# A change to a kernel

A Trainium2 kernel in raw Bass. Each change is traced through the code before it is run; then its result is given, and at the end why.

## The inputs

From the reference program:

~~~python
D_MODEL = 1024
BATCH = 1
SEQ = 512
DEPTH = 1
GDN_HEADS = 8
GDN_DK = 128
GDN_DV = 128
GDN_CONV = 4
GDN_CHUNK = 64
DSA_HEADS = 8
DSA_KV_HEADS = 2
DSA_DH = 128
IDX_HEADS = 8
IDX_DIM = 64
TOPK_MAX = 256
Q_BLOCK = 128
D_FF = 2816
FFN_CONV = 3
EPS = 1e-6
GDN_QK_W = GDN_HEADS * GDN_DK
GDN_V_W = GDN_HEADS * GDN_DV
GDN_CONV_CH = 2 * GDN_QK_W + GDN_V_W
DSA_Q_W = DSA_HEADS * DSA_DH
DSA_KV_W = DSA_KV_HEADS * DSA_DH
IDX_Q_W = IDX_HEADS * IDX_DIM
IN_SPLITS = (GDN_CONV_CH, GDN_V_W, GDN_HEADS, GDN_HEADS,
             DSA_Q_W, DSA_KV_W, DSA_KV_W, IDX_Q_W, IDX_DIM, IDX_HEADS,
             D_MODEL, D_MODEL)
N_IN = GDN_CONV_CH + GDN_V_W + 2 * GDN_HEADS + DSA_Q_W + 2 * DSA_KV_W + IDX_Q_W + IDX_DIM + IDX_HEADS + 2 * D_MODEL
DEPTH_2 = 2
N_A = DEPTH_2 // 2
N_B = DEPTH_2 - N_A
RMS_EPS = 1e-6
FOX_HEADS = 16
FOX_HEAD_DIM = D_MODEL // FOX_HEADS
FOX_WIDTH = FOX_HEADS * FOX_HEAD_DIM
MLA_HEADS = 16
MLA_NOPE = 64
MLA_ROPE = 32
MLA_V = 64
def setup_inputs(seed=0):
    out = dict(first_inputs(seed))
    for name, value in second_inputs(seed + 1).items():
        if name != "x":
            out[name + "_2"] = value
    return out
def setup_inputs(seed=0):
    import zlib
    import numpy as np
    out = dict(_drawn_inputs(seed))
    spreads = {}
    factors = {'gdn_norm_g': 6.115,
     'idx_k_norm_g': 5.148,
     'branch_gate_b': 8.0,
     'norm2_g': 3.099,
     'ffn_conv_b': 2.92,
     'attn_norm_2': 4.992,
     'ffn_norm_2': 2.843,
     'kv_norm_2': 8.0,
     'ckv_norm_2': 8.0,
     'cq_norm_2': 8.0,
     'final_norm_2': 2.79}
    for name, (base, spread) in spreads.items():
        noise = np.random.default_rng([zlib.crc32(name.encode()), seed]).standard_normal(out[name].shape)
        drawn = base * np.exp(spread * noise) if base else spread * noise
        out[name] = __import__('jax').numpy.asarray(drawn.astype(out[name].dtype))
    for name, factor in factors.items():
        out[name] = (out[name] * factor).astype(out[name].dtype)
    return out
~~~

## The kernel

This version passes the check below. Parts that the changes do not touch are left out, as marked.

~~~python
from contextlib import ExitStack
import numpy as np
import concourse.bass as bass
from concourse import mybir
F32 = mybir.dt.float32
F32R = mybir.dt.float32r
BF16 = mybir.dt.bfloat16
I32 = mybir.dt.int32
ACT = mybir.ActivationFunctionType
ALU = mybir.AluOpType
AX = mybir.AxisListType.X
P = 128
# ... lines 13 to 15 left out
DT = D // P
# ... lines 17 to 29 left out
SEGS = [("misc", 1, 8), ("gk", 8, 8), ("gq", 8, 8), ("gv", 8, 8), ("zga", 16, 8),
        ("idx", 5, 8), ("dkv", 4, 8), ("dqs", 8, 8), ("gb", 8, 8), ("wout", 8, 8),
        ("c0up", 16, 8), ("c0dn", 8, 8), ("c1up", 16, 8), ("c1dn", 8, 8), ("c2up", 12, 8), ("c2dn", 8, 6),
        ("fv0", 4, 8), ("ff", 1, 8), ("fv1", 4, 8), ("fqk", 16, 8), ("fo", 8, 8),
# ... lines 34 to 36 left out
BASE, KT, CNT = {}, {}, {}
_n = 0
for _name, _c, _k in SEGS:
    BASE[_name], CNT[_name], KT[_name] = _n, _c, _k
    _n += _c
PANELS = _n
KT_OF = [k for _, c, k in SEGS for _ in range(c)]
# ... lines 44 to 59 left out
ORDER = [("norm1", "norm", 0), ("ikn", "norm", 0), ("gb", "y", 8), ("wout", "sq", 8), ("norm2", "norm", 0),
         ("c", "y", FT), ("c2dn", "sq", 16), ("final1", "norm", 0), ("an0", "norm", 0),
         ("foxo", "ya", 8), ("fo", "sq", 8), ("fn0", "norm", 0), ("s", "y", FT), ("s2dn", "sq", 8),
         ("kvn", "norm", 0), ("an1", "norm", 0), ("ckvsq", "sq", 2), ("ckvn", "norm", 0), ("cqsq", "sq", 6),
         ("cqn", "norm", 0), ("mlao", "ya", 8), ("mo", "sq", 8), ("fn1", "norm", 0), ("m", "y", FT),
         ("m2dn", "sq", 8), ("final2", "norm", 0)]
XR, YR, YH, SQ, NROW, NTMP, NHI = {}, {}, {}, {}, {}, {}, {}
SQ_END = {}
_x = _y = _yh = _sq = _row = _tmp = _hi = 0
for _name, _kind, _c in ORDER:
    XR[_name], YR[_name], YH[_name], SQ[_name] = _x, _y, _yh, _sq
# ... lines 71 to 86 left out
def build(nc, I, out):
    with ExitStack() as ctx:
# ... lines 89 to 93 left out
        xh, xl = sb("xh", [P, DT, T], F32R), sb("xl", [P, DT, T], F32R)
        yh = sb("yh", [P, DT, T], F32R)
        yh_at = nc.sbuf_base - 4 * DT * T
        yl = sb("yl", [P, DT, T], F32R)
# ... lines 98 to 155 left out
        gate_silu, prod_done, yh_done = sem("gate_silu"), sem("products_gated"), sem("y_hi")
        s_out = sem("stored")
        block = ctx.enter_context(nc.Block())
        def wait(eng, s, v, base=0):
            if isinstance(v, int) and v <= 0:
                return
            eng.wait_ge(s, v + base if base else v)
# ... lines 163 to 165 left out
        def each_panel(eng, seg, step):
            base, cnt = BASE[seg], CNT[seg]
# ... lines 168 to 170 left out
        def load(sp, seg, after=None):
            kt, base = KT[seg], BASE[seg]
# ... lines 173 to 179 left out
        def split_hi(act, n, half, par, kt):
            act.wait_ge(w_raw[par], (half + 1) * 16)
            cols = slice(0, kt * P)
            if n in PARTED:
                act.wait_ge(p_mm, PARTED.index(n) + 1)
                act.activation(wh[:, par, 0:CUT * P], raw[:, par, 0:CUT * P], ACT.Copy).then_inc(p_hi, 1)
                cols = slice(CUT * P, kt * P)
            wait(act, mm_done, n - 1)
            act.activation(wh[:, par, cols], raw[:, par, cols], ACT.Copy).then_inc(w_hi, 1)
        def split_lo(dve, n, half, par, kt):
            dve.wait_ge(w_hi, n + 1)
            cols = slice(CUT * P if n in PARTED else 0, kt * P)
            dve.tensor_tensor(wl[:, par, cols], raw[:, par, cols], wh[:, par, cols].bitcast(F32),
                              ALU.subtract).then_inc(w_lo, 1)
        PARTED = [BASE[name] + 2 for name in ("wout", "fo", "mo")]
# ... lines 195 to 201 left out
        def split_part_lo(dve, n):
# ... lines 203 to 205 left out
            dve.tensor_tensor(wl[:, n % 2, cols], raw[:, n % 2, cols], wh[:, n % 2, cols].bitcast(F32), ALU.subtract)\
                .then_inc(p_lo, 1)
        def split_and(eng, split, seg, post, post_first=False):
            base = BASE[seg]
            def step(n, t, q, r):
                par = (base + r) % 2
                if split is split_lo and n + 2 in PARTED:
# ... lines 213 to 217 left out
                elif n + 2 < PANELS:
                    split(eng, n + 2, (n + 2) // 2, par, KT_OF[n + 2])
# ... lines 220 to 222 left out
        def products(pe, seg, hi, lo, tile0=0, ready=None, between=None, first=0):
            kt, base = KT[seg], BASE[seg]
# ... lines 225 to 243 left out
        def first_panels(eng, seg, step):
            for t in range(2):
                step(BASE[seg] + t, t, 0, t)
        def split_first(eng, split, seg, post):
            def step(n, t, q, r):
                split(eng, n + 2, (n + 2) // 2, n % 2, KT_OF[n + 2])
# ... lines 250 to 252 left out
        def products_first(pe, seg, hi, lo, tile0=0, ready=None):
            def step(n, t, q, r):
                for k in range(KT[seg]):
                    if ready is not None and t == 0:
                        pe.wait_ge(ready[0], ready[1] + k + 1)
                    slice_k(pe, n, n % 2, k, KT[seg], hi, lo, tile0)
            first_panels(pe, seg, step)
        def slice_k(pe, n, par, k, kt, hi, lo, tile0, free=None):
            weights_ready(pe, n, k)
            if k == 0:
                wait(pe, out_free, n - 1 if free is None else free)
            w, x, bank = B(k), tile0 + k, pb[par]
            pe.matmul(bank[:, :], wh[:, par, w], hi[:, x, :], start=(k == 0), stop=False)
            pe.matmul(bank[:, :], wh[:, par, w], lo[:, x, :], start=False, stop=False)
            last = pe.matmul(bank[:, :], wl[:, par, w], hi[:, x, :], start=False, stop=(k == kt - 1))
            if k == kt - 1:
                last.then_inc(mm_done, 1)
            elif k == CUT - 1 and n + 2 in PARTED:
                last.then_inc(p_mm, 1)
# ... lines 272 to 300 left out
        def norm_pool(pool, name):
# ... lines 302 to 305 left out
            if dst != "h":
                hi, lo, rdy = (xh, xl, x_ready) if dst == "x" else (yh, yl, y_ready)
                t0 = 2 if name == "cqn" else 0
                for t in range(cnt):
                    pool.wait_ge(n_hi, NHI[name] + t + 1)
                    pool.tensor_tensor(lo[:, t0 + t, :], tmpb[:, t % 2, :], hi[:, t0 + t, :].bitcast(F32),
                                       ALU.subtract).then_inc(rdy, 1)
# ... lines 313 to 333 left out
        def norm_act(act, name):
            cnt, dst, own = NORMS[name]
            hi = xh if dst == "x" else yh
# ... lines 337 to 340 left out
        def late_place(name):
            hi, lo, rdy, base = (xh, xl, x_ready, XR) if NORMS[name][1] == "x" else (yh, yl, y_ready, YR)
# ... lines 343 to 346 left out
        def late_lo(dve, name, t, src, gain=None):
# ... lines 348 to 352 left out
            dve.scalar_tensor_tensor(out=tile_of(lo, tt), in0=src, scalar=V(gain or name, t),
                                     in1=tile_of(hi, tt).bitcast(F32), op0=ALU.mult, op1=ALU.subtract).then_inc(rdy, 1)
# ... lines 355 to 430 left out
        def hidden_dve(dve, l, ch, norm=None):
# ... lines 432 to 455 left out
            split_and(dve, split_lo, f"{l}{ch}up", post, True)
        def hidden_act(act, l, ch):
            first, cnt = PAIRS[ch]
            def product_hi(q):
                act.wait_ge(prod_done, q + (HIDDEN_BEFORE[l] + first + 1))
                act.activation(tile_of(yh, q), pr, ACT.Copy).then_inc(yh_done, 1)
# ... lines 462 to 473 left out
            split_and(act, split_hi, f"{l}{ch}up", post)
            product_hi(cnt - 1)
        def hidden_pool(pool, l, ch):
            first, cnt = PAIRS[ch]
            def body(q):
                pool.wait_ge(yh_done, q + (YH[l] + first + 1))
                pool.tensor_tensor(tile_of(yl, q), pr, tile_of(yh, q).bitcast(F32), ALU.subtract).then_inc(y_ready, 1)
# ... lines 481 to 513 left out
        ZGA = BASE["zga"]
# ... lines 515 to 522 left out
        def solve(dve, a, b):
            for j in range(a, b):
# ... lines 525 to 530 left out
                m = dve.tensor_tensor(rest, rest, pr, ALU.subtract)
# ... lines 532 to 571 left out
        def conv_pe(pe):
            for m in range(ZGA + ALONE):
                for k in range(8):
                    if m == 0:
                        pe.wait_ge(x_ready, XR["norm1"] + k + 1)
                    slice_k(pe, m, m % 2, k, 8, xh, xl, 0)
# ... lines 578 to 632 left out
        def conv_act(act):
            for m in range(ZGA + ALONE):
                split_hi(act, m + 2, (m + 2) // 2, m % 2, 8)
# ... lines 636 to 714 left out
        def conv_dve(dve):
            for m in range(ZGA + ALONE):
# ... lines 717 to 720 left out
                split_lo(dve, m + 2, (m + 2) // 2, m % 2, 8)
# ... lines 722 to 729 left out
                if m == 2:
                    dve.wait_ge(g_mis, 3)
                    dve.scalar_tensor_tensor(out=misc[RB, :], in0=ra[RB, :], scalar=0.0, in1=rb_[RB, :], op0=ALU.min,
                                             op1=ALU.subtract)
# ... lines 734 to 749 left out
                if m == 10:
                    dve.wait_ge(g_ln, 1)
                    lk, c1 = three(ss[:, 0, :]), three(cc[:, 0, :])
                    dve.scalar_tensor_tensor(out=bj, in0=lk, scalar=-0.5, in1=gcol, op0=ALU.mult, op1=ALU.subtract)
# ... lines 754 to 762 left out
                if m in (11, 19):
                    dve.wait_ge(g_rh, 1 + (m == 19))
                    at = 2 * (m == 19)
                    dve.tensor_tensor(rowsR[0:8, at + 1, :], pb[6][0:8, :], rowsR[0:8, at, :].bitcast(F32), ALU.subtract)\
# ... lines 767 to 801 left out
        def pair_fill(pe, i, slot):
            lengths = SLOTS[pair_panels(i)]
            first = sum(lengths[:slot])
            for x in range(first, first + lengths[slot]):
                n = PAIR0[i] + x // 8
                slice_k(pe, n, n % 2, x % 8, 8, xh, xl, 0)
# ... lines 808 to 908 left out
        def gdn_act(act):
            def gate(n):
                split_hi(act, n + 2, n // 2 + 1, n % 2, 8)
# ... lines 912 to 945 left out
        def gdn_dve(dve):
            def gate(n):
                split_lo(dve, n + 2, n // 2 + 1, n % 2, 8)
                gate_dve(dve, n)
            for i in range(GITER):
# ... lines 951 to 953 left out
                for lv, l in enumerate(LV):
                    for s in range(2):
# ... lines 956 to 958 left out
                        dve.tensor_tensor(odd, odd, packed(b[1][:, 0:256], l), ALU.subtract).then_inc(g_tu, 1)
# ... lines 960 to 1002 left out
        IDX = BASE["idx"]
        DKV, DQS, GB = BASE["dkv"], BASE["dqs"], BASE["gb"]
# ... lines 1005 to 1010 left out
        d_vt, d_vr, d_vh, d_vl, d_s, d_m, d_e, d_n, d_pt, d_th, d_tl, d_o, d_y = (
            sem("att_" + n) for n in "v_turned v_raw v_hi v_lo logits maxima exps normalised turned turned_hi "
# ... lines 1013 to 1022 left out
        def index_pe(pe):
# ... lines 1024 to 1030 left out
            for p in range(17):
# ... lines 1032 to 1034 left out
                for k in range(8):
# ... lines 1036 to 1043 left out
                    slice_k(pe, n, n % 2, k, 8, xh, xl, 0)
# ... lines 1045 to 1057 left out
        def index_act(act):
            for p in range(17):
# ... lines 1060 to 1075 left out
                split_hi(act, n + 2, (n + 2) // 2, n % 2, 8)
# ... lines 1077 to 1088 left out
        def index_pool(pool):
# ... lines 1090 to 1096 left out
            for p in range(5, 17 + GBF):
                n = IDX + p
                split_lo(pool, n + 2, (n + 2) // 2, n % 2, 8)
# ... lines 1100 to 1105 left out
                if p == 13:
                    for g in range(2):
                        pool.wait_ge(d_vr, g + 1)
                        pool.wait_ge(d_vh, g + 1)
                        pool.tensor_tensor(vD[:, 1, :, B(g)], blk(vraw[g]), vD[:, 0, :, B(g)].bitcast(F32), ALU.subtract)\
                            .then_inc(d_vl, 1)
        def index_dve(dve):
            for p in range(7):
                n = IDX + p
                if p == 1:
                    dve.wait_ge(i_mean, 1)
                    dve.tensor_tensor(xc, DS[:, 16, :], pb[4][:, :], ALU.subtract).then_inc(i_key, 1)
# ... lines 1118 to 1124 left out
                if p == 3:
                    for half in range(2):
                        rows = slice(64 * half, 64 * half + 64)
                        dve.wait_ge(i_kh, half + 1)
                        dve.tensor_tensor(ikl[rows, half, :], ikn[rows, :], ikh[rows, half, :].bitcast(F32), ALU.subtract)\
# ... lines 1130 to 1141 left out
                if p < 5:
                    split_lo(dve, n + 2, (n + 2) // 2, n % 2, 8)
                if 1 <= p < 5:
# ... lines 1145 to 1147 left out
                    dve.tensor_tensor(iql[:, p - 1, :], pb[n % 2][:, :], iqh[:, p - 1, :].bitcast(F32), ALU.subtract)\
# ... lines 1149 to 1177 left out
        def dsa_pe(pe):
            def panel_slices(some):
                for t, k in some:
                    n = GB + t
                    if t < 8:
                        slice_k(pe, n, n % 2, k, 8, xh, xl, 0)
                    else:
                        pe.wait_ge(y_ready, YR["gb"] + k + 1)
                        slice_k(pe, n, n % 2, k, 8, yh, yl, 0)
# ... lines 1187 to 1246 left out
        def dsa_act(act):
            for h_ in range(-1, 9):
                p, c = dsa_p[(h_ + 1) % 2], (h_ + 1) % 2
                def exps(j):
                    act.wait_ge(d_m, 3 * h_ + 4 + j)
                    for i in GROUPS[j]:
                        at, col_ = p[:, POFF[i]:POFF[i] + (i + 1) * P], slice(COL[i], COL[i] + 1)
                        m = act.activation(at, at, ACT.Exp, bias=dm[:, c, col_], scale=-1.0, accum_out=ds_[:, c, col_])
                    m.then_inc(d_e, 1)
# ... lines 1256 to 1259 left out
                if h_ + 1 < 8:
                    exps(0)
# ... lines 1262 to 1265 left out
                if h_ + 1 < 8:
                    exps(1)
                    exps(2)
                if 0 <= h_ < 8:
                    turned(2)
                if h_ >= 1:
                    act.wait_ge(gate_mul, h_)
                    act.activation(yh[:, h_ - 1, :], sgb[h_ - 1], ACT.Copy).then_inc(yh_done, 1)
                    act.dma_start(h[:, h_ - 1, :], I["x"][h_ - 1]).then_inc(s_xt[h_ - 1], 16)
                if h_ in DDONE:
                    t = DDONE[h_]
                    split_hi(act, GB + t + 2, (GB + t + 2) // 2, (GB + t) % 2, 8)
                    gb_gate(act, t)
        def dsa_dve(dve):
            for h_ in range(-1, 9):
                p, c = dsa_p[(h_ + 1) % 2], (h_ + 1) % 2
                def low(t):
                    bank, c0, w = TURNED[t]
                    dve.wait_ge(d_th, 3 * h_ + t + 1)
                    dve.tensor_tensor(pTd[:, 1, c0:c0 + w], bank, pTd[:, 0, c0:c0 + w].bitcast(F32), ALU.subtract)\
# ... lines 1286 to 1320 left out
        def dsa_pool(pool):
            for h_ in range(0, 10):
                if h_ - 1 in DDONE:
                    n = GB + DDONE[h_ - 1] + 2
                    pool.wait_ge(w_lo, n)
                    split_lo(pool, n, n // 2, n % 2, 8)
                if h_ >= 2:
                    t = h_ - 2
                    pool.wait_ge(yh_done, t + 1)
                    pool.tensor_tensor(yl[:, t, :], sgb[t], yh[:, t, :].bitcast(F32), ALU.subtract).then_inc(y_ready, 1)
# ... lines 1331 to 1336 left out
        h_qk, h_ql, h_kb = (sem("fox_" + n) for n in "qk_hi q_lo kb".split())
# ... lines 1338 to 1348 left out
        def decay_dve(dve, step):
            if step == 0:
                dve.wait_ge(out_free, BASE["ff"] + 1)
# ... lines 1352 to 1357 left out
            if step == 2:
                dve.wait_ge(f_2, 2)
                dve.drain()
                dve.tensor_tensor(frow2[R16, :], frow[R16, :], frow2[R16, :], ALU.subtract)
# ... lines 1362 to 1366 left out
                dve.scalar_tensor_tensor(out=dec_lo[R16, :], in0=frow[R16, :], scalar=-8.0, in1=dec_hi[R16, :].bitcast(F32),
                                         op0=ALU.mult, op1=ALU.subtract).then_inc(f_1, 1)
# ... lines 1369 to 1384 left out
        h_s, h_m, h_e, h_n, h_t, h_th, h_tl, h_o, h_y = d_s, d_m, d_e, d_n, d_pt, d_th, d_tl, d_o, d_y
        h_hot, h_b, h_f = (sem("heads_" + n) for n in "one_hot lower_half y_lo".split())
# ... lines 1387 to 1391 left out
        class Heads:
# ... lines 1393 to 1403 left out
            def panel(self, h_):
                if self.name == "mla" and h_ == 0:
                    return BASE["uqa"]
                if h_ >= 16:
                    return BASE[self.nxt] + h_ - 16
                return BASE["uqb"] + h_ - 1 if self.name == "mla" else BASE["fqk"] + h_
# ... lines 1410 to 1413 left out
        FOX = Heads("fox", 8, 0.125, None, None, vF_, fox_p,
                    [pTf[:, 0, 0:512], pTf[:, 0, 512:1024], pTf[:, 0, 1024:1280]],
                    [pTf[:, 1, 0:512], pTf[:, 1, 512:1024], pTf[:, 1, 1024:1280]],
                    [take(0, T), take(T, T)], take(2 * T, T), 8, (xh, xl, 0), "fo")
# ... lines 1418 to 1421 left out
        MLA = Heads("mla", 24, 96.0 ** -0.5, qM3, lambda h_: kM[:, h_, :], vM_, mla_p,
                    [xh[:, 0, :], xh[:, 1, :], pT2[:, 0, :]], [xl[:, 0, :], xl[:, 1, :], pT2[:, 1, :]],
                    [ssq[:, :], rrow[:, :]], take(41 * T, T), 6, (xh, xl, 2), "mo")
        def heads_pe(pe, A):
            def panel_slices(some):
                for hp, k in some:
                    n = A.panel(hp)
                    if hp < 16:
                        slice_k(pe, n, n % 2, k, A.kt, *A.operand)
                    else:
                        pe.wait_ge(h_f, A.first // 2 + k - 3)
                        slice_k(pe, n, n % 2, k, 8, yh, yl, 0)
            def dots(h_):
                g = A.first + h_
                pe.wait_ge(out_free, (BASE["uv1"] if A.name == "mla" and h_ == 0 else A.panel(h_)) + 1)
                if A.name == "fox":
# ... lines 1438 to 1440 left out
                    pe.wait_ge(h_kb, 3 * h_ + 3)
                for j, group in enumerate(GROUPS):
                    wait(pe, h_m, 3 * g - 2 + j)
                    for i in group:
                        s_, nk = spot(i), slice(0, (i + 1) * P)
                        if A.name == "fox":
# ... lines 1447 to 1451 left out
            def turn(h_, t):
                g, p = A.first + h_, A.p[h_ % 2]
                if t == 0:
                    pe.wait_ge(h_n, g + 1)
# ... lines 1456 to 1493 left out
        def project_act(act, h_):
            c = h_ % 3
            act.wait_ge(out_free, FOX.panel(h_) + 1)
            if h_ >= 3:
                act.wait_ge(h_s, 3 * (FOX.first + h_) - 6)
            act.activation(QA[LO, c, :], qk[LO, :], ACT.Copy).then_inc(h_qk, 1)
            act.activation(KA[HI64, c, :], qk[HI64, :], ACT.Copy).then_inc(h_qk, 1)
        def project_dve(dve, h_):
            dve.wait_ge(h_qk, 2 * h_ + 1)
            dve.tensor_tensor(QA[HI64, h_ % 3, :], qk[LO, :], QA[LO, h_ % 3, :].bitcast(F32), ALU.subtract).then_inc(h_ql, 1)
        def project_pool(pool, h_):
            c = h_ % 3
            pool.drain()
            pool.wait_ge(h_qk, 2 * h_ + 2)
            pool.tensor_tensor(KB_[c][LO, :], qk[HI64, :], KA[HI64, c, :].bitcast(F32), ALU.subtract).then_inc(h_kb, 1)
            pool.drain()
            pool.tensor_copy(KA[LO, c, :], KA[HI64, c, :]).then_inc(h_kb, 1)
            pool.drain()
            pool.tensor_copy(QB[LO, c, :], QA[LO, c, :]).then_inc(h_kb, 1)
            pool.drain()
        def heads_act(act, A):
            for h_ in range(-1, 17):
                g = A.first + h_
                p, c = A.p[(h_ + 1) % 2], (h_ + 1) % 2
                def exps(j):
                    act.wait_ge(h_m, 3 * (g + 1) + j + 1)
                    for i in GROUPS[j]:
                        at, col = p[:, POFF[i]:POFF[i] + (i + 1) * P], slice(COL[i], COL[i] + 1)
                        m = act.activation(at, at, ACT.Exp, bias=hm[:, c, col], scale=-1.0, accum_out=hs[:, c, col])
                    m.then_inc(h_e, 1)
                def turned(t):
# ... lines 1525 to 1544 stand in the diff
                    turned(1)
                if h_ + 1 < 16:
# ... lines 1547 to 1555 stand in the diff
                    act.wait_ge(h_y, g)
                    act.activation(yh[:, h_ // 2 - 1, :], A.y[(h_ // 2 - 1) % 2], ACT.Copy).then_inc(yh_done, 1)
        def project(dve, A, h_):
            n = A.panel(h_)
            bank = pb[n % 2]
            dve.wait_ge(mm_done, n + 1)
            if A.name == "mla":
                if h_ >= 3:
                    dve.wait_ge(h_s, 3 * (A.first + h_) - 6)
# ... lines 1565 to 1571 stand in the diff
            for h_ in range(-1, 17):
                g, c = A.first + h_, (h_ + 1) % 2
                p = A.p[c]
                def low(t):
                    bank, w = ((5, 512), (6, 512), (5, 256))[t]
                    dve.wait_ge(h_th, 3 * g + t + 1)
                    dve.tensor_tensor(A.lo[t][:, 0:w], pb[bank][:, 0:w], A.hi[t][:, 0:w].bitcast(F32), ALU.subtract)\
                        .then_inc(h_tl, 1)
                def halves():
                    p_, s = (h_ - 1) // 2, (h_ - 1) % 2
                    dve.wait_ge(h_b, g - 8)
                    if s == 0 and p_ >= 2:
                        dve.wait_ge(h_f, A.first // 2 + p_ - 5)
                    dve.tensor_tensor(A.y[p_ % 2][HALF[s], :], pb[7][HALF[0], :], A.tmp[HALF[0], :], ALU.add).then_inc(h_y, 1)
                def scaled():
                    dve.wait_ge(h_e, 3 * (g + 1) + 3)
                    dve.reciprocal(hr[:, c, :], hs[:, c, :])
                    dve.drain()
                    for i in (3, 2, 0, 1):
                        at = p[:, POFF[i]:POFF[i] + (i + 1) * P]
                        m = dve.tensor_scalar(at, at, hr[:, c, COL[i]:COL[i] + 1], None, ALU.mult)
                    m.then_inc(h_n, 1)
                if A.name == "mla" and h_ + 2 < 16:
                    project(dve, A, h_ + 2)
                for j, group in enumerate(GROUPS):
                    if h_ + 1 < 16:
                        dve.wait_ge(h_s, 3 * (g + 1) + j + 1)
                        if j == 0:
                            wait(dve, h_t, 3 * g)
                        for i in group:
                            m = dve.tensor_tensor_reduce(p[:, POFF[i]:POFF[i] + (i + 1) * P], spot(i), causal[:, (3 - i) * P:T],
                                                         -A.scale, -FILL, ALU.add, ALU.min, hm[:, c, COL[i]:COL[i] + 1])
                        m.then_inc(h_m, 1)
                    if j == (2 if A.name == "fox" else 0) and h_ >= 1:
# ... lines 1606 to 1620 stand in the diff
            if h_ >= 3:
                pool.wait_ge(h_s, 3 * (FOX.first + h_) - 6)
            pool.drain()
            pool.tensor_copy(QB[HI64, h_ % 3, :], mats[HI64, MO["hot"], h_:h_ + 1].broadcast_to([64, T])).then_inc(h_hot, 1)
            pool.drain()
        def fox_zeros(pool):
            pool.wait_ge(n_ms, NROW["final1"] + 2)
            pool.drain()
            for r in range(3):
                pool.tensor_scalar(KB_[r].rearrange("p (c t) -> p c t", t=P), rep(ident, NB), 0.0, None, ALU.mult).then_inc(i_z, 1)
            pool.drain()
        def heads_pool(pool, A):
            if A.name == "fox":
                for h_ in range(3):
                    one_hot(pool, h_)
# ... lines 1636 to 1653 stand in the diff
            order = [(k, b) for k in range(2) for b in range(NB)] if first and not last else \
                [(k, b) for b in range(NB) for k in range(2)]
            for k, b in order:
                if b == 0 and ready is not None:
                    pe.wait_ge(ready[0], ready[1] + k + 1)
                if first and k == 0 and freed is not None:
                    freed(b)
                w = slice(k * T, k * T + T)
                pe.matmul(pb[banks[b]][:, :], xh[:, x + k, B(b)], wh[:, par, w], start=first and k == 0, stop=False)
                pe.matmul(pb[banks[b]][:, :], xh[:, x + k, B(b)], wl[:, par, w], start=False, stop=False)
                m = pe.matmul(pb[banks[b]][:, :], xl[:, x + k, B(b)], wh[:, par, w], start=False, stop=last and k == 1)
                if last and k == 1 and b < NB - 1:
                    m.then_inc(v_mm, 1)
            m.then_inc(mm_done, 1)
        def v_tile(A, b, half, lo):
            return A.v[:, b, 8 * half:8 * half + 8, 64 * lo:64 * lo + 64]
        def by_head(ap):
            return ap.rearrange("p (h d) -> p h d", d=64)
        def v_hi_act(act, A, n, half, banks, col=None):
            if A.name == "fox":
                act.wait_ge(n_dg, NROW["final1"] + 1)
            for b in range(NB):
                if b < NB - 1:
                    act.wait_ge(v_mm, V_BEFORE[A.name] + 3 * half + b + 1)
                else:
                    act.wait_ge(mm_done, n + 1)
                act.activation(v_tile(A, b, half, 0), by_head(pb[banks[b]][:, :]), ACT.Copy,
                               scale=1.0 if col is None else col[:, b:b + 1]).then_inc(v_hi, 1)
        def v_lo_dve(dve, A, n, half, banks, col=None):
            for b in range(NB):
                dve.wait_ge(v_hi, VH_BEFORE[A.name] + 4 * half + b + 1)
                hi, lo, src = v_tile(A, b, half, 0).bitcast(F32), v_tile(A, b, half, 1), by_head(pb[banks[b]][:, :])
                if col is None:
                    m = dve.tensor_tensor(lo, src, hi, ALU.subtract)
                else:
                    m = dve.scalar_tensor_tensor(out=lo, in0=src, scalar=col[:, b:b + 1], in1=hi, op0=ALU.mult,
                                                 op1=ALU.subtract)
                m.then_inc(out_free if A.name == "fox" or b == NB - 1 else v_lo, 1)
        V_BEFORE, VH_BEFORE = {"fox": 0, "mla": 6}, {"fox": 0, "mla": 8}
# ... lines 1693 to 1791 left out
        def _(act):
            for t in range(DT):
                act.wait_ge(s_xt[t], 16)
                act.activation(kF[:, t, :], h[:, t, :], ACT.Square).then_inc(first_sq, 1)
            split_hi(act, 0, 0, 0, KT_OF[0])
            norm_act(act, "norm1")
            split_hi(act, 1, 0, 1, KT_OF[1])
            act.wait_ge(s_mats, 16)
            act.activation(identb[:, :], ident, ACT.Copy).then_inc(s_maskb, 1)
            act.activation(maskTb[:, :], M("maskT"), ACT.Copy).then_inc(s_maskb, 1)
            act.activation(selR[0:8, :, :], ident[0:8, 0:8].unsqueeze(2).broadcast_to([8, GH, P]), ACT.Copy).then_inc(g_sel, 1)
            act.wait_ge(s_set, 3)
            conv_act(act)
            gdn_act(act)
            index_act(act)
            for t in range(GBF):
                split_hi(act, GB + t + 2, (GB + t + 2) // 2, (GB + t) % 2, 8)
                gb_gate(act, t)
            dsa_act(act)
            split_and(act, split_hi, "wout", square_h(act, "wout", "norm2"))
            act.wait_ge(s_gain, 1)
            for ch in range(3):
                hidden_act(act, "c", ch)
                split_and(act, split_hi, f"c{ch}dn",
                          square_h(act, "c2dn", "an0", "an0f", "final1") if ch == 2 else None)
            split_and(act, split_hi, "fv0", lambda n, t, q, r, bank: v_hi_act(act, FOX, n, 0, VB, rb2) if t == 3 else None)
            split_and(act, split_hi, "ff", None)
            decay_act(act, 0)
            def fv1_act(n, t, q, r, bank):
                if t == 0:
                    decay_act(act, 1)
# ... lines 1823 to 1831 stand in the diff
            for ch in range(3):
                hidden_act(act, "s", ch)
                split_and(act, split_hi, f"s{ch}dn", square_h(act, "s2dn", "kvn") if ch == 2 else None)
                if ch == 0:
                    act.wait_ge(r_ang, 1)
                    act.activation(cs, ang, ACT.Sin).then_inc(r_cs, 1)
            def kva_post(n, t, q, r, bank):
                if t < 2:
                    act.wait_ge(mm_done, BASE["kva"])
                    for k in range(4 * t, 4 * t + 4):
                        late_hi(act, "an1", k, h[:, k, :])
            split_and(act, split_hi, "kva", kva_post)
            act.wait_ge(out_free, BASE["kva"] + 3)
            act.wait_ge(mm_done, BASE["kva"] + 3)
            for t in range(2):
                square(act, "ckvsq", t, t, ckr[:, t, :])
            act.wait_ge(r_kr, 1)
            act.activation(kM[HI64, 0, :], pb[2][HI64, :], ACT.Copy).then_inc(r_k0, 1)
            def dq_post(n, t, q, r, bank):
                if t == 4:
                    for k in range(2):
                        act.wait_ge(c_n, k + 1)
                        act.activation(xh[:, k, :], ckr[:, k, :], ACT.Copy).then_inc(c_hi, 1)
                act.wait_ge(out_free, n + 1)
                late_hi(act, "cqn", t, cqr[:, t, :])
                square(act, "cqsq", t, r, cqr[:, t, :])
            split_and(act, split_hi, "dq", dq_post)
            def uk_post(n, t, q, r, bank):
                for o in range(NB):
                    k_tile_wait(act, n, t, o)
                    act.activation(kM[LO, 8 * t + 2 * o, :], pb[KB[t][o]][LO, :], ACT.Copy).then_inc(k_ea, 1)
            split_and(act, split_hi, "uk", uk_post)
            split_and(act, split_hi, "uv0", lambda n, t, q, r, bank: v_hi_act(act, MLA, n, 0, VB0))
            split_and(act, split_hi, "uqa", None)
            split_and(act, split_hi, "uv1", lambda n, t, q, r, bank: v_hi_act(act, MLA, n, 1, VB0))
            heads_act(act, MLA)
            split_and(act, split_hi, "mo", square_h(act, "mo", "fn1"))
            for ch in range(3):
                hidden_act(act, "m", ch)
                split_and(act, split_hi, f"m{ch}dn", square_h(act, "m2dn") if ch == 2 else None)
        @block.vector
        def _(dve):
# ... lines 1874 to 1882 left out
            split_lo(dve, 0, 0, 0, KT_OF[0])
            late_row(dve, "norm1", rrow[:, :])
            for t in range(DT + 1):
# ... lines 1886 to 1890 left out
                if t >= 1:
                    dve.wait_ge(n_hi, t)
                    dve.tensor_tensor(xl[:, t - 1, :], tmpb[:, (t - 1) % 2, :], xh[:, t - 1, :].bitcast(F32),
                                      ALU.subtract).then_inc(x_ready, 1)
            split_lo(dve, 1, 0, 1, KT_OF[1])
# ... lines 1896 to 1901 left out
            split_and(dve, split_lo, "wout", add_to_h(dve, "norm2", None, True), True)
# ... lines 1903 to 1905 left out
            for ch in range(3):
                hidden_dve(dve, "c", ch, "norm2" if ch == 0 else None)
                split_and(dve, split_lo, f"c{ch}dn", add_to_h(dve, "an0", "an0f") if ch == 2 else add_to_h(dve), True)
# ... lines 1909 to 1915 left out
            dve.tensor_scalar(rb2, rb2, 1.0 / D, EPS, ALU.mult, ALU.add).then_inc(n_ev, 1)
            dve.wait_ge(n_pw, NROW["an0"] + 1)
            dve.tensor_tensor(rb2, ra_, rb2, ALU.mult)
            dve.drain()
            dve.tensor_tensor(blk(diag[:, :]), rep(ident, NB), bc(rb2, P), ALU.mult).then_inc(n_dg, 1)
            def final_h(t):
                dve.scalar_tensor_tensor(out=tile_of(h, t), in0=tile_of(h, t), scalar=V("final1", t),
                                         in1=pb[7][:, :], op0=ALU.mult, op1=ALU.mult)
            def fv0_post(n, t, q, r, bank):
                if t == 0:
                    late_row(dve, "final1", rrow[:, :])
                    dve.tensor_tensor(blk(diag[:, :]), rep(ident, NB), bc(ra_, P), ALU.mult).then_inc(n_dg, 1)
                if t == 2:
                    dve.wait_ge(n_row, NROW["final1"] + 2)
                if t >= 2:
                    final_h(t - 2)
                if t == 3:
                    v_lo_dve(dve, FOX, n, 0, VB, rb2)
            split_and(dve, split_lo, "fv0", fv0_post)
            def ff_post(n, t, q, r, bank):
                dve.wait_ge(mm_done, n + 1)
                dve.tensor_tensor(frow, bank[:, :], rrow[:, :], ALU.mult).then_inc(out_free, 1)
            split_and(dve, split_lo, "ff", ff_post)
            decay_dve(dve, 0)
            def fv1_post(n, t, q, r, bank):
                if t < 2:
                    decay_dve(dve, t + 1)
                final_h(t + 2)
                if t < 2:
                    final_h(6 + t)
# ... lines 1946 to 1954 stand in the diff
            late_diag(dve, "fn0", D)
            for ch in range(3):
                hidden_dve(dve, "s", ch, "fn0" if ch == 0 else None)
                split_and(dve, split_lo, f"s{ch}dn", add_to_h(dve, "kvn") if ch == 2 else add_to_h(dve), True)
                if ch == 0:
                    rope_dve(dve)
            late_diag(dve, "kvn", D)
            def kva_post(n, t, q, r, bank):
                if t == 0:
                    late_row(dve, "kvn", rrow[:, :])
                    dve.wait_ge(r_cs, 1)
                    dve.tensor_tensor(rt, cs, rrow[:, :], ALU.mult)
                    dve.wait_ge(out_free, n)
                dve.wait_ge(mm_done, n + 1)
                if t < 2:
                    dve.tensor_tensor(ckr[:, t, :], bank[:, :], rrow[:, :], ALU.mult).then_inc(out_free, 1)
                else:
                    dve.drain()
                    dve.tensor_tensor(rt, bank[:, :], rt, ALU.mult).then_inc(out_free, 1)
                if t >= 1:
                    for k in range(4 * t - 4, 4 * t):
                        late_lo(dve, "an1", k, h[:, k, :])
            split_and(dve, split_lo, "kva", kva_post, True)
            def dq_post(n, t, q, r, bank):
                if t == 2:
                    late_diag(dve, "ckvn", 256)
                if t == 3:
                    late_row(dve, "ckvn", rck)
                    for k in range(2):
# ... lines 1984 to 1986 left out
                if t == 4:
                    for k in range(2):
                        dve.wait_ge(c_hi, k + 1)
                        dve.tensor_tensor(xl[:, k, :], ckr[:, k, :], xh[:, k, :].bitcast(F32), ALU.subtract)\
# ... lines 1991 to 1994 left out
            split_and(dve, split_lo, "dq", dq_post, True)
# ... lines 1996 to 2003 left out
            split_and(dve, split_lo, "uk", uk_post)
            split_and(dve, split_lo, "uv0", lambda n, t, q, r, bank: v_lo_dve(dve, MLA, n, 0, VB0))
# ... lines 2006 to 2009 left out
            split_and(dve, split_lo, "uqa", lambda n, t, q, r, bank: project(dve, MLA, 0))
            split_and(dve, split_lo, "uv1", lambda n, t, q, r, bank: v_lo_dve(dve, MLA, n, 1, VB0))
            heads_dve(dve, MLA)
            split_and(dve, split_lo, "mo", add_to_h(dve, "fn1"), True)
            late_diag(dve, "fn1", D)
            for ch in range(3):
                hidden_dve(dve, "m", ch, "fn1" if ch == 0 else None)
                split_and(dve, split_lo, f"m{ch}dn", add_to_h(dve), True)
            norm_dve(dve, "final2", h, D, "final2")
        @block.tensor
        def _(pe):
# ... lines 2021 to 2029 left out
            for t in range(GBF):
                for k in range(8):
                    slice_k(pe, GB + t, (GB + t) % 2, k, 8, xh, xl, 0)
            dsa_pe(pe)
            products(pe, "wout", yh, yl, first=2)
            for ch in range(3):
                products(pe, f"c{ch}up", xh, xl, ready=(x_ready, XR["norm2"]), between=late_pe(pe, "norm2") if ch == 0 else None)
                products(pe, f"c{ch}dn", yh, yl, ready=(y_ready, YR["c"] + PAIRS[ch][0]))
            def two_sums():
                pe.wait_ge(ssq_done, SQ_END["final1"])
                for k, total in enumerate((ssq[:, :], ssq2)):
                    for b in range(NB):
                        m = pe.matmul(pb[7][:, k * NB + b:k * NB + b + 1], total[:, B(b)], ones[:, 0:1], start=True, stop=True)
                    m.then_inc(n_ms, 1)
            def row_r1():
                pe.wait_ge(n_dg, NROW["final1"] + 2)
                pe.matmul(pb[7][:, :], ones, diag[:, :], start=True, stop=True).then_inc(n_row, 1)
            for t in range(4):
                token_products(pe, BASE["fv0"] + t, 2 * t, t == 0, t == 3, VB, None, (x_ready, XR["an0"] + 2 * t))
                if t == 0:
                    two_sums()
                if t == 1:
                    norm_pe_row(pe, "final1")
                if t == 2:
                    row_r1()
            for k in range(8):
                slice_k(pe, BASE["ff"], BASE["ff"] % 2, k, 8, xh, xl, 0, BASE["fv0"])
            for t in range(4):
                token_products(pe, BASE["fv1"] + t, 2 * t, t == 0, t == 3, VB,
                               lambda b: pe.wait_ge(out_free, BASE["fv0"] + b + 1))
# ... lines 2060 to 2066 stand in the diff
                products(pe, f"s{ch}up", xh, xl, ready=(x_ready, XR["fn0"]), between=late_pe(pe, "fn0") if ch == 0 else None)
                products(pe, f"s{ch}dn", yh, yl, ready=(y_ready, YR["s"] + PAIRS[ch][0]))
            products(pe, "kva", xh, xl, ready=(x_ready, XR["kvn"]), between=late_pe(pe, "kvn"))
            def k_rope():
                pe.wait_ge(out_free, BASE["kva"] + 3)
                pe.matmul(pb[2][:, :], M("ropesel"), rt, start=True, stop=True).then_inc(r_kr, 1)
            products(pe, "dq", yh, yl, ready=(y_ready, YR["an1"]),
                     between={(0, 7): k_rope, (2, 0): lambda: norm_pe(pe, "ckvn", row=False),
                              (3, 3): lambda: norm_pe_row(pe, "ckvn")})
            pe.wait_ge(c_lo, 2)
            pe.wait_ge(r_k0, 1)
            for t in range(2):
                n = BASE["uk"] + t
                pe.wait_ge(w_lo, n + 1)
                for o in range(NB):
                    if t == 1 and o < 2:
                        pe.wait_ge(out_free, BASE["uk"])
                    if t == 1 and o >= 2:
                        pe.wait_ge(k_ev, o - 1)
                        pe.wait_ge(k_ea, o - 1)
                    bank = pb[KB[t][o]][:, :]
                    for k in range(2):
                        w = B(2 * o + k)
                        pe.matmul(bank, wh[:, n % 2, w], xh[:, k, :], start=(k == 0), stop=False)
                        pe.matmul(bank, wh[:, n % 2, w], xl[:, k, :], start=False, stop=False)
                        m = pe.matmul(bank, wl[:, n % 2, w], xh[:, k, :], start=False, stop=(k == 1))
                    m.then_inc(k_mm if o < NB - 1 else mm_done, 1)
                if t == 0:
                    norm_pe(pe, "cqn", row=False)
                else:
                    norm_pe_row(pe, "cqn")
            def freed_by_k(b):
                if b % 2 == 0:
                    pe.wait_ge(k_ev, 3 + 3 * (b // 2))
                else:
                    pe.wait_ge(out_free, BASE["uk"] + 1 + b // 2)
                pe.wait_ge(k_ea, (3, 4, 7, 8)[b])
            def freed_by_v(b):
                if b < NB - 1:
                    pe.wait_ge(v_lo, b + 1)
                else:
                    pe.wait_ge(out_free, BASE["uv0"] + 1)
            token_products(pe, BASE["uv0"], 0, True, True, VB0, freed_by_k)
            for k in range(6):
                pe.wait_ge(x_ready, XR["cqn"] + k + 1)
                slice_k(pe, BASE["uqa"], BASE["uqa"] % 2, k, 6, xh, xl, 2)
            token_products(pe, BASE["uv1"], 0, True, True, VB0, freed_by_v)
            for k in range(6):
                slice_k(pe, BASE["uqb"], BASE["uqb"] % 2, k, 6, xh, xl, 2)
            pe.wait_ge(r_kall, 15)
            heads_pe(pe, MLA)
            products(pe, "mo", yh, yl, first=2)
            for ch in range(3):
                products(pe, f"m{ch}up", xh, xl, ready=(x_ready, XR["fn1"]), between=late_pe(pe, "fn1") if ch == 0 else None)
                products(pe, f"m{ch}dn", yh, yl, ready=(y_ready, YR["m"] + PAIRS[ch][0]))
# ... lines 2122 to 2155 left out
def _layout(a):
# ... lines 2157 to 2167 left out
        for ch, (first, cnt) in enumerate(PAIRS):
# ... lines 2169 to 2171 left out
    r.update(fqk=f[:, 0:2048].reshape(D, 2, 16, 64).transpose(0, 2, 1, 3).reshape(D, 2048), ff=_spread([(0, f[:, 3072:])]),
# ... lines 2173 to 2226 left out
~~~

## The check

Each version is built for the chip and then run in the instruction-level simulator with its race detector on. The run must end, and the outputs must be finite and agree with the reference within bounds. A version can fail by a data race, a semaphore race, a deadlock, NaN or inf, wrong values, a read of memory that it has not written, or a refusal by the build. The simulator fills memory that was never written with NaN and refuses most reads of bytes that still belong to an earlier tile.

## Change 1, to the kernel above

~~~diff
--- before.py
+++ after.py
@@ -1525,20 +1525,26 @@
                     bank, w = ((5, 512), (6, 512), (5, 256))[t]
                     act.wait_ge(h_t, 3 * g + t + 1)
                     act.activation(A.hi[t][:, 0:w], pb[bank][:, 0:w], ACT.Copy).then_inc(h_th, 1)
+                def next_panel():
+                    if h_ + 4 < 18:
+                        n = A.panel(h_ + 4)
+                        split_hi(act, n, n // 2, n % 2, KT_OF[n])
+                fox = A.name == "fox"
+                early = fox and h_ < 13
+                if fox and h_ >= 0:
+                    next_panel()
                 if h_ >= 1:
                     act.wait_ge(h_o, g)
                     wait(act, h_y, g - 1)
                     act.activation(A.tmp[HALF[0], :], pb[7][HALF[1], :], ACT.Copy).then_inc(h_b, 1)
-                early = A.name == "fox" and h_ + 2 < 16
-                if early:
+                if fox and h_ + 2 < 16:
                     project_act(act, h_ + 2)
+                if not fox or h_ < 0:
+                    next_panel()
+                if h_ + 1 < 16:
                     exps(0)
-                    exps(1)
-                elif h_ + 1 < 16:
-                    if h_ + 4 < 18:
-                        n = A.panel(h_ + 4)
-                        split_hi(act, n, n // 2, n % 2, KT_OF[n])
-                    exps(0)
+                    if early:
+                        exps(1)
                 if 0 <= h_ < 16:
                     wait(act, h_o, g)
                     turned(0)
@@ -1547,9 +1553,6 @@
                     if not early:
                         exps(1)
                     exps(2)
-                if early and h_ + 4 < 18:
-                    n = A.panel(h_ + 4)
-                    split_hi(act, n, n // 2, n % 2, KT_OF[n])
                 if 0 <= h_ < 16:
                     turned(2)
                 if h_ >= 2 and h_ % 2 == 0:
@@ -1565,7 +1568,8 @@
                 dve.tensor_tensor(A.q[h_ % 3], bank[:, :], cs, ALU.mult).then_inc(out_free, 1)
             else:
                 wait(dve, h_qk, 2 * h_)
-                wait(dve, h_kb, 3 * h_)
+                if h_ >= 1:
+                    dve.wait_ge(h_kb, 3 * h_ - 2)
                 wait(dve, h_ql, h_)
                 dve.tensor_tensor(qk, bank[:, :], rrow[:, :], ALU.mult).then_inc(out_free, 1)
         def heads_dve(dve, A):
@@ -1606,15 +1610,19 @@
                         halves()
                 if A.name == "fox" and h_ + 2 < 16:
                     project_dve(dve, h_ + 2)
+                low_first = A.name == "mla" and h_ != 14
                 if 0 <= h_ < 16:
                     low(0)
                     low(1)
-                    if A.name == "mla" or h_ >= 13:
+                    if low_first:
                         low(2)
                 if h_ + 1 < 16:
                     scaled()
-                if 0 <= h_ < 13 and A.name == "fox":
+                if 0 <= h_ < 16 and not low_first:
                     low(2)
+                if h_ == 16:
+                    dve.wait_ge(yh_done, YH[{"fox": "foxo", "mla": "mlao"}[A.name]] + 8)
+                    dve.tensor_tensor(yl[:, 7, :], A.y[1], yh[:, 7, :].bitcast(F32), ALU.subtract).then_inc(h_f, 1)
                 if A.name == "fox" and h_ + 3 < 16:
                     project(dve, A, h_ + 3)
         def one_hot(pool, h_):
@@ -1636,18 +1644,22 @@
                 decay_pool(pool)
                 project_pool(pool, 0)
             for h_ in range(-1, 17):
-                if A.name == "fox" and h_ + 2 < 16:
+                if A.name == "fox" and h_ < 0:
                     project_pool(pool, h_ + 2)
                 if h_ + 4 < 18:
                     n = A.panel(h_ + 4)
                     pool.wait_ge(w_lo, n)
                     split_lo(pool, n, n // 2, n % 2, KT_OF[n])
+                if h_ >= 3 and h_ % 2 == 1:
+                    t = (h_ - 3) // 2
+                    if h_ == 15:
+                        pool.wait_ge(h_n, A.first + 16)
+                    pool.wait_ge(yh_done, YH[{"fox": "foxo", "mla": "mlao"}[A.name]] + t + 1)
+                    pool.tensor_tensor(yl[:, t, :], A.y[t % 2], yh[:, t, :].bitcast(F32), ALU.subtract).then_inc(h_f, 1)
+                if A.name == "fox" and 0 <= h_ and h_ + 2 < 16:
+                    project_pool(pool, h_ + 2)
                 if A.name == "fox" and 0 <= h_ and h_ + 3 < 16:
                     one_hot(pool, h_ + 3)
-                if h_ >= 2 and h_ % 2 == 0:
-                    t = h_ // 2 - 1
-                    pool.wait_ge(yh_done, YH[{"fox": "foxo", "mla": "mlao"}[A.name]] + t + 1)
-                    pool.tensor_tensor(yl[:, t, :], A.y[t % 2], yh[:, t, :].bitcast(F32), ALU.subtract).then_inc(h_f, 1)
         def token_products(pe, n, x, first, last, banks, freed=None, ready=None):
             pe.wait_ge(w_lo, n + 1)
             par = n % 2
@@ -1823,9 +1835,9 @@
                 if t == 3:
                     v_hi_act(act, FOX, n, 1, VB, rb2)
             split_and(act, split_hi, "fv1", fv1_act)
-            split_hi(act, BASE["fqk"] + 2, BASE["fqk"] // 2 + 1, BASE["fqk"] % 2, 8)
             act.wait_ge(f_3, 1)
             project_act(act, 0)
+            split_hi(act, BASE["fqk"] + 2, BASE["fqk"] // 2 + 1, BASE["fqk"] % 2, 8)
             heads_act(act, FOX)
             split_and(act, split_hi, "fo", square_h(act, "fo", "fn0"))
             act.dma_start(posi, I["pos"].broadcast_to([P, T])).then_inc(s_pos, 16)
@@ -1946,9 +1958,9 @@
                 if t == 3:
                     v_lo_dve(dve, FOX, n, 1, VB, rb2)
             split_and(dve, split_lo, "fv1", fv1_post)
-            split_lo(dve, BASE["fqk"] + 2, BASE["fqk"] // 2 + 1, BASE["fqk"] % 2, 8)
             project(dve, FOX, 0)
             project_dve(dve, 0)
+            split_lo(dve, BASE["fqk"] + 2, BASE["fqk"] // 2 + 1, BASE["fqk"] % 2, 8)
             project(dve, FOX, 1)
             heads_dve(dve, FOX)
             split_and(dve, split_lo, "fo", add_to_h(dve, "fn0"), True)
@@ -2060,7 +2072,7 @@
             for t in range(2):
                 n = BASE["fqk"] + t
                 for k in range(8):
-                    slice_k(pe, n, n % 2, k, 8, xh, xl, 0, BASE["ff"] + 1 + 4 * t)
+                    slice_k(pe, n, n % 2, k, 8, xh, xl, 0, BASE["ff"] + 1)
             heads_pe(pe, FOX)
             products(pe, "fo", yh, yl, first=2)
             for ch in range(3):
~~~

### Trace

1. Hunks in order.
 - `heads_act`: `next_panel` holds `split_hi` for panel h_+4 (raw, `wh`, `w_hi`). For fox with h_>=0 it comes first in the trip. `early` shrinks from h_<=13 to h_<=12.
 - `project`: the wait `h_kb` 3h_ becomes 3h_-2.
 - `heads_dve`: `low(2)` moves relative to `scaled()`. DVE writes `yl[:, 7, :]` and increments `h_f`.
 - `heads_pool`: `project_pool` moves after the split. The `yl` subtraction for tile t moves from trip 2t+2 to 2t+3, and tile 7 leaves Pool.
 - Entry to fox: the split of `fqk`+2 moves after projection 0 on Act and DVE.
 - PE: panel `fqk`+1 waits `out_free` >= ff+1, not ff+5.

2. Does `next_panel` at the head of a trip starve? At fox h_=0 it splits panel 4 and needs `mm_done` n-1, meaning panel 2 finished. DVE's `project` of panel 2 stands at the end of its trip -1 and waits for the same product. At h_=5, panel 9 needs panel 7, which DVE's trip 4 needs. At h_=13, panel 17 needs panel 15, which DVE's trip 12 needs. The old `project_act(h_+2)` in the same Act trip already waited on `out_free` of panel h_+2, which implies that product. What moved is only its place before `h_o` g and `h_y` g-1. Panel h_+2 needs splits from trip h_-2, and the printed waits tie it to nothing in Act's trip h_. No cycle shows.

3. Is `wh[par]` overwritten too early? `wait(act, mm_done, n - 1)` travels inside `split_hi`, so every product of the panel two earlier is finished. The `split_lo` of that earlier panel preceded those products through `w_lo`. For h_=-1 and for mla the split stands before `exps(0)`, with the same waits. The `h_ + 4 < 18` bound gives h_=13 as the last trip, within the old h_+1<16 branch.

4. The `h_kb` count: `project_pool(h)` makes three increments, 3h+1 to 3h+3. Only the first operation reads `qk`; the other two copy `KA` and `QA`. For `project` of head 1 the wait is 1; for head 8 it is 22 = 3·7+1; for head 15 it is 43 = 3·14+1. Each is the last Pool read of `qk` for the previous head. The Act reads are covered by `h_qk` 2h_ and the DVE read by `h_ql` h_.

5. Do Pool's two later copies lose a guard? `QB[LO, c]` reads `QA[LO, c]`. Act rewrites that slot for head h+3 after `h_s` of head h. `dots(h)` waits `h_kb` 3h+3 first. The `KA[LO, c]` copy is ordered by the same chain, so the looser wait in `project` affects only `qk`.

6. Pool's order, middle trip h_=5: split panel 9, `yl[1]`, `project_pool(7)`, then the one-hot of head 8. The split needs `w_hi` from Act's trip 5, now early in that trip. `yl[1]` waits for `yh_done` 2, which Act gives at the end of trip 4. `project_pool(7)` needs `project_act(7)` in Act's trip 5. DVE's `project` of head 8, at the end of trip 5, waits `h_kb` 22, the first operation of `project_pool(7)`. Nothing before it on Pool waits for DVE's trip 5 end. Trip -1 keeps `project_pool(1)` first. No loop forms.

7. `low(2)` after `scaled()`: `scaled` waits for all three `exps` of head h_+1. Act issues `exps(2)` before `turned(2)` in both forms. At fox h_=13 Act now runs `exps(0)`, `turned(0)`, `turned(1)`, `exps(1)`, `exps(2)`, `turned(2)`; DVE runs low 0, low 1, `scaled`, low 2. The maxima needed by `exps` precede the lows on DVE. At h_=15 `scaled` is skipped and `low(2)` still runs once. For mla h_=14 the same order holds, and the others keep the old one. `h_tl` still counts three per head in the order 0, 1, 2.

8. Reuse of `A.y`: with first=8, `halves` for pair p_ waits `h_f` >= p_-1. Pair 2 at h_=5 waits 1, given by Pool's trip 3. Pair 6 at h_=13 waits 5, tile 4, Pool trip 11. Pair 7 at h_=15 waits 6, tile 5, Pool trip 13. With first=24 the values are 8 higher, matching the eight increments of fox. The added `h_n` first+16 at Pool's trip 15 is reached by `scaled` at DVE's trip 14, which waits for none of that Pool trip.

9. DVE tile 7: DVE's `halves` at h_=16 increments `h_y`. Act waits `h_y` g, writes `yh[:, 7, :]` and gives `yh_done`. DVE waits for `YH`+8 and subtracts. Source and `yh` are both ordered by semaphores, and the operands are SBUF and legal. `h_f` totals eight still.

10. Can two engines' `h_f` increments be confused? PE waits `h_f` >= first//2+k-3, so 7 for k=6 and 8 for k=7. Pool's tile 6 waits `yh_done` 7 and `h_n`; DVE's tile 7 has no direct wait for tile 6, only the 6 of step 8. DVE's increment could make 7 unless PE passed its k=6 wait before the product of head 15 that leads to tile 7. Tile 7 depends on that product through `h_o`, `h_b`, `h_y` and `yh_done`. The PE order of those slices is in lines left out. If k=6 comes before the last output product, the increment is ordered; otherwise it is a semaphore race. The printed lines settle neither.

11. Panel `fqk`+1's bank: offsets from fv0 are ff=4, fv1=5, fqk=9, so `fqk`+1 (10) has ff's parity. The ff product waits only for `BASE["fv0"]`, before the v reads of fv0 release their banks, so in code that passes its bank lies outside `VB`. The ff reader is `ff_post`, whose `out_free` increment reaches ff+1, exactly the new wait. Decay's lines are partly left out and cannot be checked in full.

12. Moving the split of `fqk`+2: `project(0)` waits for panel 0's product and needs no split of panel 2. Act's `project_act(0)` waits `out_free`, given by `project(0)`; `project_dve(0)` waits Act's first half; DVE's `split_lo` then waits Act's `split_hi`, now after the projection on Act as well. Both engines use the same order. Pool's split of panel 3 waits `w_lo` n, so the panel 2 split remains ordered before it.

13. Weighing: queues, counts and reuse close on printed waits. The riskiest new access is the shared `h_f` increment of step 10; what would order it is the chain `h_o`, `h_b`, `h_y`, `yh_done` 8 behind PE's k=6 wait, whose placement is unseen. The secondary risk is the looser `fqk`+1 wait. The forecast is a pass, with a semaphore race as the likeliest failure.

Verdict before the run: it passes the check (chance of passing: 62 in 100).

### Result

The version failed with a semaphore race.

~~~text
SemaphoreRace: DVE (I-7371) increments semaphore 236:heads_y_lo from 7 to 8 and is not ordered after PE (I-15300)'s wait for it >= 7, which can be met by Pool (I-1417) (incremented it to 7) and also by this update: on hardware the wait may pass after either.
~~~

## Trying a fix

Step 10 found this: semaphore 236 is `h_f`, PE's wait for 7 is fox k=6, Pool's update is tile 6 and DVE's 7 to 8 is tile 7. DVE needs a wait for Pool's count; written through `A.first`, it also mends mla's 15 to 16.

~~~diff
--- before.py
+++ after.py
@@ -1623,4 +1623,5 @@
                 if h_ == 16:
                     dve.wait_ge(yh_done, YH[{"fox": "foxo", "mla": "mlao"}[A.name]] + 8)
+                    dve.wait_ge(h_f, A.first // 2 + 3)
                     dve.tensor_tensor(yl[:, 7, :], A.y[1], yh[:, 7, :].bitcast(F32), ALU.subtract).then_inc(h_f, 1)
                 if A.name == "fox" and h_ + 3 < 16:
~~~

DVE now waits for `h_f` 7 in fox and 15 in mla, so its increment follows every increment that PE's k=6 wait counts. Pool's trip 15 needs only `h_n` from DVE's trip 14 and `yh_done` of tile 6, both before DVE's trip 16, so no cycle forms. Totals stay eight per block. The remaining risk is a fault in mla or in unseen buffer sharing that the first message hid. Chance of passing: 85 in 100.

The patched version passed the check.

The run confirms that `dve.wait_ge(h_f, A.first // 2 + 3)` cures the fault in fox and that no second fault was hidden behind it in this check; the patched version was not run on a chip. The same line covers mla, which no run tested alone. It orders DVE's tile 7 subtraction after Pool's tile 6, and the rest of the change stays.

## Why change 1 failed

For a wait for at least a count, an increment that the wait did not count is safe when it is ordered after the wait, or after the increments that the wait counted. This rule comes from the check's tools. Tile 7's increment had neither order on the printed lines.

In the kernel before the change Pool alone made all eight increments, in tile order, so each count stood for its tile.

A chip could be harmed (not run): the Trainium skill's architecture page says engines synchronize only through semaphores, so PE could multiply with `yl[:, 6, :]` before Pool has written it.

The trace in hindsight. Step 10 found the place and the right numbers: "tile 7 has no direct wait for tile 6, only the 6 of step 8". It then let an unseen PE order stand as a possible cure ("The printed lines settle neither"), and step 13 turned that into a pass. Step 13's "queues, counts and reuse close on printed waits" was false for the `h_f` count, which step 10 had left open. No printed line put PE's k = 6 wait ahead of head 15's output, so a semaphore race was the better forecast.

Step 9 closed the DVE tile on its operands and `yh_done`, and noted that "`h_f` totals eight still"; this holds, but the total does not show which engine makes the seventh count, the question that step 10 took up. Comparing Pool's waits in trip 15 (`h_n`, `yh_done`) with DVE's `h_ == 16` waits shows that neither set orders tile 6 before tile 7.

Step 13's second concern, the looser `fqk` + 1 wait, remains in the patched version; the check raised nothing there. The counts in steps 4, 8 and 11 hold on recount.

To carry over. When one of a counted semaphore's increments moves to another engine, check each wait that should not count that increment but could be met by it: the increment must be ordered after that wait, or after the increments that the wait counts, for example by a wait for the previous count on the new engine. An unchanged total says nothing about which tile a count stands for.
